# A change to a kernel

A Trainium2 kernel in raw Bass. Each change is traced through the code before it is run; then its result is given, and at the end why.

## The inputs

From the reference program:

~~~python
D_MODEL = 1024
BATCH = 1
SEQ = 256
DEPTH = 2
DEC_BATCH = 8
DEC_SEQ = 4
PAST_LEN = 2048
PAGE_SIZE = 128
POOL_WINDOWS = (2, 4, 8, 16)
N_POOL_GROUPS = len(POOL_WINDOWS)
POOL_GROUP = D_MODEL // 8
POOL_W = N_POOL_GROUPS * POOL_GROUP
POOL_STATE = max(POOL_WINDOWS) - 1
ATT_GROUPS = ((128, 1), (512, 4), (2048, 16))
N_ATT_GROUPS = len(ATT_GROUPS)
HEAD_DIM = 64
HEADS_PER_GROUP = D_MODEL // 128
N_ATT_HEADS = N_ATT_GROUPS * HEADS_PER_GROUP
GROUP_W = HEADS_PER_GROUP * HEAD_DIM
QKV_W = N_ATT_GROUPS * GROUP_W
ATT_OUT_W = GROUP_W
N_BRANCH = 2
IN_COLS = POOL_W + 3 * QKV_W + N_BRANCH * D_MODEL
Q_BLOCK = 128
ALIBI_MAX = 8.0
D_FF = ((8 * D_MODEL // 3 + 255) // 256) * 256
N_EXPERTS = 8
TOP_K = 2
D_FF_EXPERT = 7 * D_MODEL // 2
MOE_BLOCK_ROWS = 512
N_DENSE = (DEPTH + 1) // 2
N_MOE = DEPTH // 2
RMS_EPS = 1e-6
NEG_INF = -1e30
kernel_name = 'hybrid_pool_dilated_attn_decoder_step'
~~~

The reference program's inputs, by name, type and shape:

~~~text
x_prompt: float32 [1, 256, 1024]
x_sample: float32 [8, 4, 1024]
state_pool: float32 [2, 8, 15, 512]
cache_kv_g0: float32 [2, 8, 128, 2, 8, 64]
cache_kv_g1: float32 [2, 8, 512, 2, 8, 64]
cache_kv_g2: float32 [2, 8, 2048, 2, 8, 64]
norm_attn: float32 [2, 1024]
w_in: float32 [2, 1024, 7168]
q_norm: float32 [2, 64]
k_norm: float32 [2, 64]
w_pool: float32 [2, 4, 128, 128]
pool_scale: float32 [2, 512]
w_branch_pool: float32 [2, 512, 1024]
w_branch_attn: float32 [2, 512, 1024]
w_out: float32 [2, 1024, 1024]
norm_ffn: float32 [2, 1024]
w1_dense: float32 [1, 1024, 2816]
w3_dense: float32 [1, 1024, 2816]
w2_dense: float32 [1, 2816, 1024]
router_w: float32 [1, 1024, 8]
router_b: float32 [1, 8]
we_gate: float32 [1, 8, 1024, 3584]
we_up: float32 [1, 8, 1024, 3584]
we_down: float32 [1, 8, 3584, 1024]
~~~

## The kernel

This version passes the check below. Parts that the changes do not touch are left out, as marked.

~~~python
import numpy as np
from contextlib import ExitStack
import concourse.bass as bass
from concourse import mybir
from concourse.alu_op_type import AluOpType as ALU
F32 = mybir.dt.float32
I32 = mybir.dt.int32
U32 = mybir.dt.uint32
F32R = mybir.dt.float32r
ACT = mybir.ActivationFunctionType
AX = mybir.AxisListType
PART = 128
D = 1024
KT = D // PART
SEQ, DB, DS = 256, 8, 4
NS = DB * DS
T = SEQ + NS
# ... lines 18 to 32 left out
FF = 2816
FT = FF // PART
# ... lines 35 to 62 left out
    for at, g, d in ((0, 0, 2 * p - keys), (SEQ, 0, 2 * p + 1 - keys), (2 * SEQ, 1, 2 * (p - f)), (2 * SEQ + PART, 2, 2 * (p - f))):
# ... lines 64 to 102 left out
class Tally:
    def __init__(self, sem, layer, before=0):
        self.sem, self.layer, self.before = sem, layer, before
    def at(self, L, n):
        return self.before + L * self.layer + n
# ... lines 108 to 139 left out
    at = BH * (v - FIRST_STEP) + 2 * part
# ... lines 141 to 157 left out
def section_pre():
    return [(("gain", 0), None)] + [(("x", tt, hf), None) for tt in range(3) for hf in range(2)]
def column_job(n):
    return ("z", n) if n < 24 else ("zv", n - 24)
def section_attention():
# ... lines 163 to 198 left out
    js += [(("wo", c), (c,)) for c in range(KT)]
    return js
def section_dense():
    js = [(("ssq", 1), None)]
    for i in range(FT // 2):
        js += [((name, 2 * i + x), None) for name in ("fa", "fb") for x in range(2)]
# ... lines 205 to 233 left out
N_GAIN = 2 * KT + PG + 2
N_IN = (IN_COLS - 2 * D) // 256
N_CACHE = 2 * HB * (1 + 2 * BH)
N_MERGE = 3 * KT // 2 + KT // 2
N_ATT = N_IN + N_CACHE + N_MERGE
N_UP, N_DOWN = 2 * (FF // 256), FT // 2
# ... lines 240 to 244 left out
    at, out, held = 0, [], []
# ... lines 246 to 252 left out
        at = (at + n) % UNITS_HELD
# ... lines 254 to 263 left out
KINDS = chunk_kinds()
C_OF = [c for c, kind in enumerate(KINDS) if kind == "W"]
W_OF = {c: w for w, c in enumerate(C_OF)}
NW_LAYER, NW_ATT = len(C_OF), sum(kind == "W" for kind in KINDS[:N_ATT])
NW = NW_LAYER + NW_ATT
CACHE_ORDER = {c: n for n, c in enumerate(c for c, kind in enumerate(KINDS) if kind == "C")}
CACHE_CHUNK = list(CACHE_ORDER)
W_MERGE, W_BRANCH, W_OUT, W_UP, W_DOWN = N_IN, N_IN + KT, N_IN + 3 * KT // 2, NW_ATT, NW_ATT + N_UP
# ... lines 272 to 279 left out
def build(nc, io):
# ... lines 281 to 288 left out
    with ctx:
        sem = lambda name: ctx.enter_context(nc.semaphore(name))
# ... lines 291 to 294 left out
        def take(n, at=None):
# ... lines 296 to 341 left out
        gain = view(take(N_GAIN), N_GAIN)
# ... lines 343 to 350 left out
        xT = view(xT_at, KT, T)
# ... lines 352 to 358 left out
        rstd = view(take(T), T)
# ... lines 360 to 363 left out
        xn_split = split_view("xn_split", xs_at, 2, KT, T)
# ... lines 365 to 398 left out
        hid_split = split_view("hid_split", q_at, 2, FT, T)
        up_a = [view(p_at + T * i, T) for i in range(4)]
        hid = [view(p_at + T * (4 + i), T) for i in range(4)]
# ... lines 402 to 450 left out
        flag_sum = view(mtake(EXTRA), EXTRA)
        flags = view(mtake(3 * EXTRA), 3, EXTRA)
        flags_i = flags.bitcast(I32)
        def slot(c):
            return slots[c % RING]
        def expert_chunk(c):
            at, n, _ = E_CHUNKS[c]
            return view(ring_at + at, n)
        full = [sem(f"psum_full{b}") for b in range(8)]
        free = [sem(f"psum_free{b}") for b in range(8)]
        loaded = [sem(f"chunk_loaded{s}") for s in range(RING)]
        expert_loaded = [sem(f"expert_chunk_loaded{s}") for s in range(E_SEMS)]
        expert_used = sem("expert_chunk_used")
        xe_ready = sem("expert_rows_ready")
        xnh_ready = sem("token_rows_high_ready")
        xnl_ready = sem("token_rows_low_ready")
        router_zeroed = sem("router_pad_zeroed")
        router_scaled = sem("router_gains_applied")
        rows_copied = sem("router_rows_copied")
        rms_done = sem("token_rms_ready")
        rstd_done = sem("token_rstd_ready")
        raw_used = sem("cache_chunk_used")
        hi_ready = sem("chunk_high_ready")
        lo_ready = sem("chunk_low_ready")
        split_used = sem("split_chunk_used")
        small_loaded = sem("small_loaded")
        state_loaded = sem("state_loaded")
        wpool_loaded = sem("wpool_loaded")
        spread_loaded = sem("spread_table_loaded")
        moe_small = sem("moe_tables_loaded")
        ones_set = sem("constants_set")
# ... lines 482 to 488 stand in the diff
        hrstd_ready = Tally(sem("head_rstd_ready"), 2)
        xh_ready = Tally(sem("xn_high_ready"), 16)
        xl_ready = Tally(sem("xn_low_ready"), 16)
        zeroed = Tally(sem("sample_tiles_zeroed"), 4)
        filled = Tally(sem("queries_placed"), 16 * HB)
        bh_ready = Tally(sem("branches_high_ready"), 2)
        bl_ready = Tally(sem("branches_low_ready"), 2)
# ... lines 496 to 501 stand in the diff
        router_loaded = sem("router_loaded")
        max_ready = Tally(sem("max_ready"), 16)
        exp_ready = Tally(sem("exp_ready"), 16)
        rden_ready = Tally(sem("rden_ready"), 16)
        p_ready = Tally(sem("probs_ready"), 16 - 2 * ACT_SCALED)
        p_first = Tally(sem("first_probs_ready"), 2 * ACT_SCALED)
        scored = Tally(sem("cache_chunk_scored"), (NQ - 1) * HB)
        s_max = Tally(sem("s_max_ready"), HB)
        s_exp = Tally(sem("s_exp_ready"), HB)
        s_rden = Tally(sem("s_rden_ready"), HB)
        s_p = Tally(sem("s_probs_ready"), HB)
        merged_ready = Tally(sem("merged_ready"), KT)
        u_stored = sem("u_rows_stored")
        v_stored = sem("v_rows_stored")
        k_stored = [sem(f"k_stored{i}") for i in range(K_HOMES)]
        copied = sem("state_copied")
        y_stored = sem("y_stored")
        route = sem("routing_steps")
        gap_done = sem("gap_exp_ready")
        flags_ready = sem("flags_ready")
        m_hot = sem("onehot_ready")
        x_hot = sem("extra_onehot_ready")
        combined = sem("all_combined")
        pad_zeroed = sem("token_pad_zeroed")
        class Sec:
            def __init__(self, where, base, start=None):
                self.where, self.base, self.start = where, base, start
            def bank(self, job):
                return self.where[job][0]
            def ps(self, job):
                return psum[:, self.bank(job), :]
# ... lines 533 to 535 left out
            def wait_full(self, e, job):
                b, u = self.where[job]
                e.wait_ge(full[b], self.base(b) + u + 1)
            def wait_read(self, e, job):
                b, u = self.where[job]
                e.wait_ge(free[b], self.base(b) + u + 2)
            def wait_before(self, e, bank):
                e.wait_ge(free[bank], self.base(bank) + self.start[bank] + 1)
            def freed(self, instruction, job):
                instruction.then_inc(free[self.where[job][0]], 1)
# ... lines 546 to 602 left out
        def _(e):
# ... lines 604 to 651 left out
            def send_dense():
                for i in range(FT // 2):
# ... lines 654 to 662 left out
            e.wait_ge(split_used, NW_LAYER + W_OUT)
# ... lines 664 to 703 left out
        def _(e):
# ... lines 705 to 723 left out
            def ssq_tile(L, S, k):
                if k == 0:
                    S.wait_free(e, ("ssq", 1))
                e.wait_ge(sq_ready.sem, sq_ready.at(L, 8 + k + 1))
                mm(S.ps(("ssq", 1))[:, 0:T], ones, work[:, k, :], k == 0, k == KT - 1,
                   full[S.bank(("ssq", 1))] if k == KT - 1 else None)
            def router_tile(k):
# ... lines 731 to 734 left out
                att_sec(1).wait_read(e, ("wo", k))
                mm(prep.ps(job)[0:RPAD, 0:T], router[:, k, :], xT[:, k, :], k == 0, k == KT - 1, mixed=True)
# ... lines 737 to 742 left out
            def project(S, job, w, rhs, n=KT, normed=None, merged=None):
                S.wait_free(e, job)
                for k in range(n):
                    if normed is not None:
                        e.wait_ge(xl_ready.sem, normed + k + 1)
# ... lines 748 to 760 left out
            pre.wait_free(e, ("gain", 0))
            turn(pre.ps(("gain", 0))[:, 0:LAYERS * N_GAIN], gain_raw[0:LAYERS * N_GAIN, :], full[pre.bank(("gain", 0))])
            e.wait_ge(ones_set, 3)
            xn_parts = [xn_split[:, 0], xn_split[:, 1]]
            def attention(L):
# ... lines 766 to 807 left out
                            mm(S.ps(("S", v, he))[:, at:at + w], tile_tokens(qT[p, 4 * g + j, 0:SEQ], qt),
                               tile_tokens(keys, qt) if g else keys, True, True,
                               full[S.bank(("S", v, he))] if g == G - 1 else None)
                for c in range(PG):
                    column_tile(("u", c), c, xl_ready.at(L, 0) if c == 0 else None)
# ... lines 813 to 969 left out
                        project(S, (f"g{n % 2}", n // 2 * 2 + x), lambda a, k: w[:, a, k, 128 * x:128 * (x + 1)], xn_parts)
                        if (n, x) == (KT - 1, 0):
                            gather_heads(1)
                    done.append(split_used)
                for kind, n in V_STEPS:
                    if kind == "V":
                        cache_values(n)
                        continue
                    gates(n)
                    if n == 0:
                        turn_s_probs(1)
                    elif n == EX0_GATE:
                        gather_heads(0)
                for i in range(KT // 2):
                    w = chunk(L, W_BRANCH + i).rearrange("p a (b k n) -> p a b k n", b=2, k=4)
                    for x in range(2):
                        for b in range(2):
                            if (i, x) == (0, 0):
                                e.wait_ge(bl_ready.sem, bl_ready.at(L, b + 1))
                            project(S, (("pb", "ab")[b], 2 * i + x), lambda a, k: w[:, a, b, k, 128 * x:128 * (x + 1)],
                                    [branch_split[b][:, a] for a in range(2)], 4)
                    done.append(split_used)
                for c in range(KT):
                    w = chunk(L, W_OUT + c // 2).rearrange("p a (k n) -> p a k n", k=KT)
                    project(S, ("wo", c), lambda a, k: w[:, a, k, 128 * (c % 2):128 * (c % 2 + 1)], merged_split,
                            merged=ml_ready.at(L, 0) if c == 0 else None)
                    if c % 2 == 1:
                        done.append(split_used)
                    if c >= 1 and L == 0:
                        ssq_tile(0, dense_sec, c - 1)
                    elif c >= 1:
# ... lines 1001 to 1013 stand in the diff
                    e.wait_ge(hl_ready, f + 1)
                    for n in range(KT):
                        job = ("fd", n)
                        if f == 0:
                            S.wait_free(e, job)
                        mm3(S.ps(job)[:, 0:T], [w[:, a, f % 2, 128 * n:128 * (n + 1)] for a in range(2)],
                            [hid_split[:, a, f, :] for a in range(2)], f == 0, f == FT - 1,
                            full[S.bank(job)] if f == FT - 1 else None)
                    if f % 2 == 1:
                        done.append(split_used)
            attention(0)
            ffn()
            attention(1)
            P = prep
            def turn_tokens(tt, hf):
                job, (a, n) = ("xt", tt, hf), TT[tt]
                P.wait_free(e, job)
                for i in range(4):
                    turn(P.ps(job)[0:n, 128 * i:128 * (i + 1)], xT[:, 4 * hf + i, a:a + n], full[P.bank(job)] if i == 3 else None)
            turn_tokens(0, 0)
            router_tile(KT - 1)
            assert not done
            turn_tokens(1, 0)
            P.wait_free(e, ("lt", 0))
            e.wait_ge(rows_copied, 2)
            for tt in range(3):
                turn(P.ps(("lt", 0))[:, 2 * RPAD * tt:2 * RPAD * (tt + 1)], rows_raw[0:2 * RPAD, 128 * tt:128 * (tt + 1)],
                     full[P.bank(("lt", 0))] if tt == 2 else None)
            for tt, hf in ((2, 0), (0, 1), (1, 1), (2, 1)):
                turn_tokens(tt, hf)
            e.wait_ge(route, R_CHOSEN)
# ... lines 1045 to 1182 left out
        def _(e):
            def copy(S, job, out, in_):
                S.wait_full(e, job)
                S.freed(e.activation(out, in_, ACT.Copy), job)
            def square(S, name, k):
                S.wait_read(e, (name, k))
                e.activation(work[:, k, :], xT[:, k, :], ACT.Square).then_inc(sq_ready.sem, 1)
            def norm(L, S, i, w, after=None):
                for k in range(KT if i == 0 else 0):
                    if after is not None:
                        square(after, "fd", k)
                    else:
                        e.activation(work[:, k, :], xT[:, k, :], ACT.Square).then_inc(sq_ready.sem, 1)
# ... lines 1196 to 1198 left out
                S.freed(e.activation(rms, S.ps(("ssq", i))[:, 0:T], ACT.Sqrt, bias=eps[:, 0:1], scale=1.0 / D), ("ssq", i))
                if i == 1:
                    split_high(L, w)
            def split_high(L, w):
# ... lines 1203 to 1206 left out
                e.activation(w_split[gw % SRING][:, 0, :], view(slot(c), CH), ACT.Copy).then_inc(hi_ready, 1)
            def split_norm(L, i):
                for k in range(KT):
                    e.wait_ge(xn_ready.sem, xn_ready.at(L, 8 * i + k + 1))
                    e.activation(xn_split[:, 0, k, :], xn[:, k, :], ACT.Copy).then_inc(xh_ready.sem, 1)
# ... lines 1212 to 1225 left out
            def attention(L):
# ... lines 1227 to 1230 left out
                split_norm(L, 0)
# ... lines 1232 to 1235 left out
                def scale(u):
                    e.wait_ge(rden_ready.sem, rden_ready.at(L, u + 1))
                    e.activation(probs[u % 4], probs[u % 4], ACT.Copy, scale=stats[:, 32 + u:33 + u]).then_inc(p_first.sem, 1)
                split_high(L, 2)
                for n in range(37):
# ... lines 1241 to 1243 left out
                    if 0 <= c < 24:
# ... lines 1245 to 1248 left out
                        S.freed(e.activation(qT[:, c, :] if c < 12 else kT[:, c - 12, :], S.ps(("z", c))[:, 0:T], ACT.Copy),
# ... lines 1250 to 1256 left out
                    if c in (13, 25):
                        job = ("hs", (c - 13) // 12)
                        S.wait_full(e, job)
                        S.freed(e.activation(head_rms[:, job[1], :], S.ps(job)[:, 0:T], ACT.Sqrt,
                                             bias=eps[:, 0:1], scale=1.0 / HD), job)
# ... lines 1262 to 1271 left out
                scale(0)
                scale(1)
                for v in range(NU + 1):
# ... lines 1275 to 1281 left out
                            copy(S, ("T", v, he), probsT[he], S.ps(("T", v, he)))
                    if v + 1 < ACT_SCALED:
                        for he in range(2):
                            scale(2 * (v + 1) + he)
                e.wait_ge(v_stored, 16 * len(K_STORES) * (L + 1))
                for m in range(REST, HB * NT):
                    cache_copy(m)
                    if m == NT + EXP_AT:
                        sample_exp(e, L, 0)
                    if m == NT + PT_AT + 2:
                        place_probs(e, L, S, 0)
                    if m == HB * NT - 11:
                        split_high(L, W_MERGE)
                sample_exp(e, L, 1)
                for n in range(KT):
                    split_high(L, W_MERGE + n + 1)
                    for x in range(2):
                        job = (f"g{n % 2}", n // 2 * 2 + x)
                        S.wait_full(e, job)
                        S.freed(e.activation(gate[2 * job[1] + n % 2], S.ps(job)[:, 0:T], ACT.Sigmoid), job)
                        if (n, x) == (KT - 1, 0):
                            S.wait_read(e, ("ex", 1))
                            e.activation(branch_split[1][:, 0], attT, ACT.Copy).then_inc(bh_ready.sem, 1)
                    if n == 0:
                        place_probs(e, L, S, 1)
                    elif n == 2:
                        S.wait_read(e, ("yp", PG - 1))
                        e.activation(branch_split[0][:, 0], poolT, ACT.Copy).then_inc(bh_ready.sem, 1)
                for i in range(KT // 2):
                    split_high(L, W_BRANCH + i + 1)
                    for c in ((2 * i - 2, 2 * i - 1) if i else ()):
                        merge_high(e, L, c)
                for c in range(KT - 2, KT):
                    merge_high(e, L, c)
                if L == 1:
                    e.activation(warm, eps, ACT.Sqrt)
# ... lines 1318 to 1323 stand in the diff
                e.activation(merged_split[0][:, c, :], merged[:, c, :], ACT.Copy).then_inc(mh_ready.sem, 1)
            def sample_exp(e, L, half):
                e.wait_ge(s_max.sem, s_max.at(L, half + 1))
                flat = s_probs[half].rearrange("p g k -> p (g k)")
                e.activation(flat, flat, ACT.Exp, bias=stats[:, half:half + 1],
                             accum_out=stats[:, 16 + half:17 + half]).then_inc(s_exp.sem, 1)
            def place_probs(e, L, S, half):
                job = ("pt", half)
                S.wait_full(e, job)
                e.wait_ge(zeroed.sem, zeroed.at(L, 4))
                ps = S.ps(job)
                e.activation(sp_all[half].rearrange("p b r -> p (b r)"), ps[:, 0:128], ACT.Copy)
                for g in (1, 2):
                    one = view(sp_at[half] + ROWS + 512 * (g - 1), 512)
                    r = e.activation(strided(one, 0, (128, BH), (32 + H, DS), (1, H)),
                                     ps[:, 128 * g:128 * (g + 1)].rearrange("p (b t h) -> p b t h", b=BH, t=DS), ACT.Copy)
                S.freed(r, job)
# ... lines 1341 to 1347 stand in the diff
                for i in range(FT // 2):
                    if i >= 1:
                        split_high(0, W_UP + 2 * i + 1)
# ... lines 1351 to 1360 stand in the diff
                hidden_high(FT - 1)
                for w in range(W_DOWN + 2, NW_LAYER):
                    split_high(0, w)
                split_high(1, 0)
            attention(0)
            ffn()
            attention(1)
            P = prep
            def token_rows(tt, hf):
                n, job = TT[tt][1], ("xt", tt, hf)
                copy(P, job, x_tok[0:n, tt, 512 * hf:512 * (hf + 1)], P.ps(job)[0:n])
            def token_high(tt, hf):
                n, cols = TT[tt][1], slice(512 * hf, 512 * (hf + 1))
                e.activation(xn_tok[0:n, 0, tt, cols], x_tok[0:n, tt, cols], ACT.Copy, scale=rstd_tok[0:n, tt:tt + 1])\
                    .then_inc(xnh_ready, 1)
            for tt in range(2):
                token_rows(tt, 0)
            P.wait_full(e, ("lt", 0))
            e.activation(rms_tok, P.ps(("lt", 0))[:, 0:6 * RPAD].rearrange("p (t c) -> p t c", t=3)[:, :, RPAD], ACT.Sqrt,
                         bias=eps[:, 0:1], scale=1.0 / D).then_inc(rms_done, 1)
            token_rows(2, 0)
            e.wait_ge(split_used, NW)
            e.wait_ge(rstd_done, 1)
            e.wait_ge(pad_zeroed, 1)
            for hf in range(2):
                for tt in range(3):
                    if hf == 1:
                        token_rows(tt, 1)
                    P.wait_read(e, ("xt", tt, hf))
                    token_high(tt, hf)
            def evict_four(S, q, k):
                job = ("xa", q, k)
                S.wait_full(e, job)
                S.freed(e.activation(xe_all[:, 4 * q:4 * q + 4, k, :], S.ps(job)[:, 0:4 * SLOTS].rearrange("p (x s) -> p x s", x=4),
                                     ACT.Copy, scale=gain[:, KT + k:KT + k + 1]), job)
            evict_four(P, 0, 0)
            def item(i, seq, kind):
                I = item_sec(seq, kind)
                ahead = kind in ("first", "steady")
                def silu(g, r):
                    job = ("eg", g, r)
                    I.wait_full(e, job)
                    I.freed(e.activation(m_sig[r][:, 0:EW[g]], I.ps(job)[:, 0:EW[g]], ACT.Silu), job)
# ... lines 1404 to 1410 left out
                if kind == "first":
                    e.wait_ge(route, R_GAP)
                    e.activation(gap_exp[:, :, 0], gap[:, :, 0], ACT.Exp).then_inc(gap_done, 1)
                for r in range(SB):
                    silu(0, r)
                for r in range(SB):
                    hidden_turned(0, r)
                for r in range(SB):
                    I.wait_read(e, ("eu", 0, r))
                    silu(1, r)
                for r in range(SB):
                    hidden_turned(1, r)
                for r in range(SB):
                    I.wait_read(e, ("gst", r))
                    I.wait_full(e, ("ed", r // 2))
                    e.activation(ye_split[:, 0, r, :], I.ps(("ed", r // 2))[:, 256 * (r % 2):256 * (r % 2 + 1)], ACT.Copy,
                                 scale=gate_slot[:, r:r + 1]).then_inc(eh_ready, 1)
            through_items(e, item)
            through_extras(e, item)
        @block.vector
        def _(e):
            def copy(S, job, out, in_):
                S.wait_full(e, job)
                S.freed(e.tensor_copy(out, in_), job)
            def split_low(L, w):
                c, gw = C_OF[w], L * NW_LAYER + w
                e.wait_ge(hi_ready, gw + 1)
                s = w_split[gw % SRING]
                e.tensor_tensor(s[:, 1, :], view(slot(c), CH), s[:, 0, :].bitcast(F32), ALU.subtract).then_inc(lo_ready, 1)
            def norm(L, S, i, w):
                if i == 0:
                    split_low(L, w)
# ... lines 1443 to 1449 stand in the diff
                    if k >= 1:
                        e.wait_ge(xh_ready.sem, xh_ready.at(L, 8 * i + k))
                        e.tensor_tensor(xn_split[:, 1, k - 1, :], xn[:, k - 1, :], xn_split[:, 0, k - 1, :].bitcast(F32),
                                        ALU.subtract).then_inc(xl_ready.sem, 1)
                if i == 1:
                    split_low(L, w)
            def add_to_x(S, name, tiles):
                for c in tiles:
                    job = (name, c)
                    S.wait_full(e, job)
                    S.freed(e.tensor_tensor(xT[:, c, :], xT[:, c, :], S.ps(job)[:, 0:T], ALU.add), job)
            def wait_x(S, name):
                for c in range(KT):
                    S.wait_read(e, (name, c))
            for b in range(8):
                e.sem_inc(free[b], 1)
            e.sem_inc(expert_used, N_EXPERT)
            e.sem_inc(x_hot, 3 * NE)
            e.sem_inc(xe_ready, NE)
            for tt, (a, n) in enumerate(TT):
                for hf in range(2):
                    job = ("x", tt, hf)
                    copy(pre, job, xT[:, 4 * hf:4 * hf + 4, a:a + n],
                         pre.ps(job).rearrange("p (k t) -> p k t", k=4)[:, :, 0:n])
            copy(pre, ("gain", 0), gains, pre.ps(("gain", 0))[:, 0:LAYERS * N_GAIN])
            pre.wait_read(e, ("gain", 0))
            pre.wait_read(e, ("x", 2, 1))
            u_all = uflat[:, :, 16 + SEQ:].rearrange("p g (b s) -> p g b s", b=DB)
            def attention(L):
                S = att_sec(L)
                at = 0
                for count in (KT, KT, PG, 1, 1):
                    r = e.tensor_copy(gain[:, at:at + count], gains[:, LAYERS * at + L * count:LAYERS * at + (L + 1) * count])
# ... lines 1483 to 1485 left out
                e.tensor_scalar(q_gain, gain[:, N_GAIN - 2:N_GAIN - 1], HD ** -0.5, None, ALU.mult).then_inc(gain_ready.sem, 1)
                e.wait_ge(gain_ready.sem, gain_ready.at(L, 2))
                if L == 0:
                    split_low(0, 0)
                norm(L, S, 0, 1)
                e.wait_ge(ones_set, 3 + L)
                for c in range(PG):
                    if c == 2:
                        split_low(L, 2)
# ... lines 1495 to 1499 left out
                    S.freed(e.tensor_copy(u_all[:, c, :, STATE:], ps[:, SEQ:T].rearrange("p (b t) -> p b t", b=DB)), job)
                def mean(g):
# ... lines 1502 to 1504 left out
                    e.tensor_tensor(first_mean, w[:, 16:32], inv_count[:, g, :], ALU.mult).then_inc(mean_ready.sem, 1)
                    e.scalar_tensor_tensor(out=pooled[:, g, 16:SEQ], in0=w[:, 32:16 + SEQ], scalar=1.0 / WINDOWS[g],
                                           in1=uflat[:, g, 32:16 + SEQ], op0=ALU.mult, op1=ALU.subtract)
                    e.scalar_tensor_tensor(
                        out=pooled[:, g, SEQ:T].rearrange("p (b t) -> p b t", b=DB),
                        in0=w[:, 16 + SEQ:UW].rearrange("p (b s) -> p b s", b=DB)[:, :, STATE:], scalar=1.0 / WINDOWS[g],
                        in1=u_all[:, g, :, STATE:], op0=ALU.mult, op1=ALU.subtract)
                    e.wait_ge(mean_ready.sem, mean_ready.at(L, 2 * g + 1))
                    e.tensor_tensor(pooled[:, g, 0:16], first_mean, uflat[:, g, 16:32], ALU.subtract)\
                        .then_inc(mean_ready.sem, 1)
                def biased(u):
# ... lines 1516 to 1519 left out
                    for g in range(G):
                        at, w = BLOCK_AT[g], BLOCK_W[g]
                        table = SEQ * qt if g == 0 else 2 * SEQ + PART * (g - 1)
                        r = e.scalar_tensor_tensor(out=p[:, at:at + w], in0=dist[:, table:table + w],
                                                   scalar=-float(SLOPES[g, 2 * j + he]), in1=S.ps(job)[:, at:at + w],
                                                   op0=ALU.mult, op1=ALU.add)
                    S.freed(r, job)
# ... lines 1527 to 1532 left out
                for n in range(37):
                    c = n - 1
                    factors_first = c in KEY_FACTORS_AT
                    if n % 2 == 0 and n // 2 + 3 < N_IN and not factors_first:
                        split_low(L, n // 2 + 3)
# ... lines 1538 to 1544 left out
                    for job in AFTER.get(c, []):
                        kind, i = job[0:2]
                        if kind == "bc":
                            S.wait_full(e, job)
                            S.wait_read(e, ("z", i))
                            t, g = (qT[:, i, :], q_gain) if i < 12 else (kT[:, i - 12, :], gain[:, N_GAIN - 1:N_GAIN])
                            S.freed(e.scalar_tensor_tensor(out=t, in0=t, scalar=g, in1=S.ps(job)[:, 0:T],
                                                           op0=ALU.mult, op1=ALU.mult), job)
# ... lines 1553 to 1556 left out
                        elif kind == "st":
# ... lines 1558 to 1561 left out
                            S.freed(r, job)
                        elif kind == "yp":
                            S.wait_full(e, job)
                            S.freed(e.tensor_scalar(poolT[:, i, :], S.ps(job)[:, 0:T], gain[:, 16 + i:17 + i], None, ALU.mult), job)
# ... lines 1566 to 1571 left out
                    if factors_first and n % 2 == 0 and n // 2 + 3 < N_IN:
                        split_low(L, n // 2 + 3)
# ... lines 1574 to 1600 left out
                def softmax_bias(half):
# ... lines 1602 to 1606 left out
                    S.freed(e.tensor_tensor(p[:, :, 128:160], s[:, :, 128:160], bias_new[:, half], ALU.add), job)
# ... lines 1608 to 1610 left out
                def softmax_scale(half):
# ... lines 1612 to 1615 left out
                    e.tensor_scalar(flat, flat, stats[:, 32 + half:33 + half], None, ALU.mult).then_inc(s_p.sem, 1)
                def new_probs(half):
                    copy(S, ("pn", half), sp_new[half][0:NS], S.ps(("pn", half))[0:NS, 0:G * 128].rearrange("p (g r) -> p g r", g=G))
                def own_columns(half):
                    S.wait_full(e, ("OS", half))
                    S.freed(e.tensor_tensor(o_own, own_head, S.ps(("OS", half)), ALU.mult), ("OS", half))
# ... lines 1622 to 1625 left out
                for m in range(REST, HB * NT):
# ... lines 1627 to 1636 left out
                    if m == HB * NT - 8:
                        split_low(L, W_MERGE)
                softmax_bias(1)
                softmax_scale(1)
                def branch_low(b, src):
                    e.wait_ge(bh_ready.sem, bh_ready.at(L, b + 1))
                    e.tensor_tensor(branch_split[b][:, 1], src, branch_split[b][:, 0].bitcast(F32), ALU.subtract)\
                        .then_inc(bl_ready.sem, 1)
                def merge_low(c):
                    e.wait_ge(mh_ready.sem, mh_ready.at(L, c + 1))
                    e.tensor_tensor(merged_split[1][:, c, :], merged[:, c, :], merged_split[0][:, c, :].bitcast(F32), ALU.subtract)\
                        .then_inc(ml_ready.sem, 1)
                for n in range(KT):
                    if n == EX0_GATE:
                        own_columns(0)
                    if n == KT - 1:
                        own_columns(1)
                    split_low(L, W_MERGE + n + 1)
                    if n == 0:
                        new_probs(1)
                    elif n == 3:
                        branch_low(0, poolT)
                    elif n == EX0_GATE + 1:
                        sample_out(0)
                sample_out(1)
                branch_low(1, attT)
                for i in range(KT // 2):
                    split_low(L, W_BRANCH + i + 1)
                    for c in (2 * i, 2 * i + 1):
                        for b in range(2):
                            n = (2 * c + b) % 4
                            job = (("pb", "ab")[b], c)
                            if c >= 2:
                                e.wait_ge(merged_ready.sem, merged_ready.at(L, c - 1))
                            S.wait_read(e, (f"g{b}", c))
                            S.wait_full(e, job)
                            S.freed(e.tensor_tensor(prod[n], gate[2 * c + b], S.ps(job)[:, 0:T], ALU.mult), job)
                        if c >= 2:
# ... lines 1675 to 1684 stand in the diff
                norm(0, S, 1, W_UP + 1)
# ... lines 1686 to 1696 stand in the diff
                    split_low(0, w)
                split_low(1, 0)
                add_to_x(S, "fd", range(KT))
                wait_x(S, "fd")
            attention(0)
            ffn()
            attention(1)
            P = prep
            e.memset(rows_raw[0:2 * RPAD, T:], 0.0).then_inc(rows_copied, 1)
            P.wait_full(e, ("rl", 0))
            P.freed(e.tensor_copy(rows_raw[0:2 * RPAD, 0:T], P.ps(("rl", 0))[0:2 * RPAD, 0:T]), ("rl", 0))
            P.wait_read(e, ("rl", 0))
            e.sem_inc(rows_copied, 1)
            e.wait_ge(rms_done, 1)
            e.reciprocal(rstd_tok, rms_tok).then_inc(rstd_done, 1)
            e.wait_ge(rstd_done, 1)
            def token_low(tt, hf):
                n, cols = TT[tt][1], slice(512 * hf, 512 * (hf + 1))
                e.wait_ge(xnh_ready, 3 * hf + tt + 1)
                e.scalar_tensor_tensor(out=xn_tok[0:n, 1, tt, cols], in0=x_tok[0:n, tt, cols], scalar=rstd_tok[0:n, tt:tt + 1],
                                       in1=xn_tok[0:n, 0, tt, cols].bitcast(F32), op0=ALU.mult, op1=ALU.subtract)\
                    .then_inc(xnl_ready, 1)
            steps = {"n": 0}
            def step(instruction, wait=True):
                instruction.then_inc(route, 1)
                steps["n"] += 1
                if wait:
                    e.wait_ge(route, steps["n"])
            P.wait_full(e, ("lt", 0))
            e.wait_ge(router_loaded, 32)
            for tt in range(3):
                step(e.scalar_tensor_tensor(out=logits[:, tt, :], in0=P.ps(("lt", 0))[:, 2 * RPAD * tt:2 * RPAD * tt + NE],
                                            scalar=rstd_tok[:, tt:tt + 1], in1=router_bias, op0=ALU.mult, op1=ALU.add), tt == 2)
# ... lines 1730 to 1736 left out
            for n, hit in enumerate((hit1, hit2)):
                for tt in range(3):
                    step(e.tensor_scalar(hit[:, tt, :], places[:, 0:NE], best_f[:, tt, n:n + 1], real[:, tt:tt + 1],
                                         ALU.is_equal, ALU.mult), tt == 2)
            step(e.tensor_tensor(chosen, hit1, hit2, ALU.add))
            assert steps["n"] == R_CHOSEN
            step(e.tensor_tensor(gap, best[:, :, 1:2], best[:, :, 0:1], ALU.subtract))
# ... lines 1744 to 1750 left out
            def gates_of():
# ... lines 1752 to 1754 left out
                step(e.tensor_tensor(gate2, gap_exp, gate1, ALU.mult))
                for hit, gv, out in ((hit1, gate1, gate_a), (hit2, gate2, gate_b)):
                    for tt in range(3):
                        step(e.tensor_scalar(out[:, tt, :], hit[:, tt, :], gv[:, tt, :], None, ALU.mult), tt == 2)
                for b in range(BLOCKS):
                    step(e.tensor_tensor(of_block(gate_of, b), gate_a, gate_b, ALU.add), b == BLOCKS - 1)
            for tt in range(3):
                job = ("pos", tt)
                P.wait_full(e, job)
                P.freed(e.scalar_tensor_tensor(out=place_1[:, tt, :], in0=P.ps(job)[:, 0:NE], scalar=1.0,
                                               in1=chosen[:, tt, :], op0=ALU.add, op1=ALU.mult), job)
# ... lines 1766 to 1775 left out
            def evict_four(S, q, k):
                job = ("xa", q, k)
                S.wait_full(e, job)
                S.freed(e.tensor_scalar(xe_all[:, 4 * q:4 * q + 4, k, :], S.ps(job)[:, 0:4 * SLOTS].rearrange("p (x s) -> p x s", x=4),
                                        gain[:, KT + k:KT + k + 1], None, ALU.mult), job)
# ... lines 1781 to 1793 left out
            step(e.tensor_tensor_scan(flag_sum[0:1, :], ones[0:1, 0:EXTRA], flag_f[0:1, :], float(NE), ALU.mult, ALU.add))
            step(e.tensor_copy(flags_i[0:1, 0, :], flag_f[0:1, :]), False)
            step(e.tensor_copy(flags_i[0:1, 2, :], flag_sum[0:1, :]), False)
            e.tensor_tensor(flags_i[0:1, 1, :], flag_sum[0:1, :], flag_f[0:1, :], ALU.subtract).then_inc(flags_ready, 1)
            def item(i, seq, kind):
# ... lines 1799 to 1801 left out
                def gates():
                    for tt in range(3):
                        e.tensor_scalar(gated[:, tt, :], places, at_item(slot_of, tt, at), at_item(gate_of, tt, at),
                                        ALU.is_equal, ALU.mult).then_inc(m_hot, 1)
                def take_gates(r):
# ... lines 1807 to 1810 left out
                    I.freed(e.tensor_reduce(gate_slot[:, r:r + 1], g, AX.X, ALU.max), job)
                def ye_low(r):
                    job = ("ed", r // 2)
                    e.wait_ge(eh_ready, SB * seq + max(r + 1, 2))
                    low = e.scalar_tensor_tensor(out=ye_split[:, 1, r, :], in0=I.ps(job)[:, 256 * (r % 2):256 * (r % 2 + 1)],
                                                 scalar=gate_slot[:, r:r + 1], in1=ye_split[:, 0, r, :].bitcast(F32),
                                                 op0=ALU.mult, op1=ALU.subtract)
                    if r in (1, 2):
                        I.freed(low, job)
                def add_rows(name, tt):
                    n = TT[tt][1]
                    for x4 in range(4):
# ... lines 1823 to 1825 left out
                        I.freed(e.tensor_tensor(x, x, I.ps(job)[0:n, 0:256], ALU.add), job)
                def hidden(g, r):
# ... lines 1828 to 1830 left out
                    I.freed(e.tensor_tensor(m_h[r][:, 0:EW[g]], m_sig[r][:, 0:EW[g]], I.ps(job)[:, 0:EW[g]], ALU.mult), job)
                if kind == "extra":
                    one_hots(0, at, x_hot)
                    for n in range(2):
                        job = ("xe", n)
                        I.wait_full(e, job)
                        for k in range(4):
                            r = e.tensor_scalar(xe_all[:, 0, 4 * n + k, :], I.ps(job)[:, SLOTS * k:SLOTS * (k + 1)],
                                                gain[:, KT + 4 * n + k:KT + 4 * n + k + 1], None, ALU.mult)
                        I.freed(r, job)
# ... lines 1841 to 1875 left out
        def _(e):
# ... lines 1877 to 1882 left out
            def attention(L):
# ... lines 1884 to 1888 left out
                if L == 1:
                    e.wait_ge(router_loaded, 32)
                    e.wait_ge(gain_ready.sem, gain_ready.at(1, 2))
                    for k in range(KT):
                        e.tensor_scalar(router[:, k, :], router[:, k, :], gain[:, KT + k:KT + k + 1], 1.0, ALU.mult, ALU.mult)\
# ... lines 1894 to 1926 left out
                def scale(u):
                    e.wait_ge(rden_ready.sem, rden_ready.at(L, u + 1))
                    e.tensor_scalar(probs[u % 4], probs[u % 4], stats[:, 32 + u:33 + u], 1.0,
                                    ALU.mult, ALU.mult).then_inc(p_ready.sem, 1)
                e.wait_ge(zeroed.sem, zeroed.at(L, 1))
                for he in range(2):
                    place_queries(e, 0, he)
                    e.wait_ge(filled.sem, filled.at(L, 8 * he + 8))
                for u in range(2 * ACT_SCALED, 2 * NU):
                    scale(u)
                S.wait_read(e, ("O", NU - 1))
                e.wait_ge(v_stored, 16 * len(K_STORES) * (L + 1))
                for a in sp_at:
                    e.memset(view(a + ROWS, 1024), 0.0).then_inc(zeroed.sem, 1)
                e.memset(stats[:, 46:47], 0.0).then_inc(zeroed.sem, 1)
                e.wait_ge(zeroed.sem, zeroed.at(L, 4))
                S.wait_full(e, ("ss", 0))
                place_queries(e, 1, 0)
                for c in range(KT):
                    if c == 0:
                        S.wait_full(e, ("ss", 1))
                    for b in range(2):
                        S.wait_read(e, (("pb", "ab")[b], c))
                    e.tensor_tensor(merged[:, c, :], prod[(2 * c) % 4], prod[(2 * c + 1) % 4], ALU.add)\
                        .then_inc(merged_ready.sem, 1)
                S.wait_read(e, ("wo", KT - 1))
                if L == 1:
                    e.memset(xn_tok[:, :, 2, :].bitcast(F32), 0.0).then_inc(pad_zeroed, 1)
            def store_rows(L, g, tt, kv, rows, signal):
                a, n = TT[tt]
                if kv == 1 and g and tt < 2:
                    dst = io[f"kv{g}_prompt"][L, 0, :, kv].rearrange("(a r) h d -> r a (h d)", r=2)[tt]
                elif tt == 2:
                    dst = io[f"kv{g}_sample"][L].rearrange("b t v h d -> (b t) v (h d)")[:, kv]
                else:
                    keep = min(SPAN[g], SEQ)
                    a -= SEQ - keep
# ... lines 1964 to 1973 stand in the diff
            attention(0)
            ffn()
            attention(1)
_INS = ["x_prompt", "x_sample", "state_pool", "cache_kv_g0", "cache_kv_g1", "cache_kv_g2", "norm_attn", "w_in", "q_norm",
        "k_norm", "w_pool", "pool_scale", "w_branch_pool", "w_branch_attn", "w_out", "norm_ffn", "w1_dense", "w3_dense",
        "w2_dense", "router_w", "router_b", "we_gate", "we_up", "we_down"]
_OUTS = [("y_prompt", (1, SEQ, D)), ("y_sample", (DB, DS, D)), ("pool_prompt", (LAYERS, 1, STATE, POOL_W)),
         ("pool_sample", (LAYERS, DB, STATE, POOL_W))]
for _g in range(G):
    _OUTS += [(f"kv{_g}_prompt", (LAYERS, 1, min(SPAN[_g], SEQ), 2, H, HD)), (f"kv{_g}_sample", (LAYERS, DB, DS, 2, H, HD))]
def kernel(**inputs):
    import concourse.bacc as bacc
    from concourse.bass_utils import run_bass_kernel_spmd
    nc = bacc.Bacc("TRN2", target_bir_lowering=False, num_devices=1)
    const_a, const_m, spread = shape_constants()
    arrays = {"in_" + n: np.ascontiguousarray(inputs[n]) for n in _INS}
    arrays["in_const_a"], arrays["in_const_m"], arrays["in_spread"] = const_a, const_m, spread
    io = {n[3:]: nc.dram_tensor(n, a.shape, mybir.dt.from_np(a.dtype), kind="ExternalInput").ap() for n, a in arrays.items()}
    for name, shape in _OUTS:
        io[name] = nc.dram_tensor("out_" + name, shape, F32, kind="ExternalOutput").ap()
    build(nc, io)
    r = run_bass_kernel_spmd(nc, [arrays], core_ids=[0])
    return tuple(r.results[0]["out_" + name] for name, _ in _OUTS)
~~~

## The check

Each version is built for the chip and then run in the instruction-level simulator with its race detector on. The run must end, and the outputs must be finite and agree with the reference within bounds. A version can fail by a data race, a semaphore race, a deadlock, NaN or inf, wrong values, a read of memory that it has not written, or a refusal by the build. The simulator fills memory that was never written with NaN and refuses most reads of bytes that still belong to an earlier tile. The race detector takes semaphore waits and drains, with what follows from them, as order. Queue order serves between TensorE's matmuls and transposes, except in the row-tile case below; on another engine it does not order a compute instruction's write after an earlier compute instruction's read, whatever the distance. It also counts as data races, when nothing orders them, two engines on one PSUM bank and 32-partition quadrant, reads included; two matmuls from different row tiles of one tiling mode into one bank and quadrant; and two Pool instructions in which different Q7 cores both read or both write the same 16 partitions, the cores being counted from each operand's start partition. A wait on an engine's compute instruction covers its earlier compute instructions. Most reads of SBUF or PSUM bytes last written under another tensor's name are refused, padding included.

## Change 1, to the kernel above

~~~diff
--- before.py
+++ after.py
@@ -482,7 +482,7 @@
         gain_ready = Tally(sem("gain_ready"), 2)
         sq_ready = Tally(sem("squares_ready"), 16)
         rstd_ready = Tally(sem("rstd_ready"), 2)
-        xn_ready = Tally(sem("xn_ready"), 16)
+        xn_ready = Tally(sem("xn_ready"), KT)
         win_ready = Tally(sem("window_ready"), 1 + 2 + 3 + 4)
         mean_ready = Tally(sem("mean_ready"), 2 * PG)
         hsq_ready = Tally(sem("head_squares_ready"), 24)
@@ -496,6 +496,8 @@
         mh_ready = Tally(sem("merged_high_ready"), KT)
         ml_ready = Tally(sem("merged_low_ready"), KT)
         hh_ready = sem("hidden_high_ready")
+        silu_ready = sem("up_silu_ready")
+        up_scaled = sem("up_scaled")
         hl_ready = sem("hidden_low_ready")
         eh_ready = sem("expert_high_ready")
         gains_loaded = sem("gains_loaded")
@@ -1001,13 +1003,14 @@
                         router_tile(c - 1)
             def ffn():
                 S = dense_sec
-                ssq_tile(0, S, KT - 1)
                 for i in range(FT // 2):
                     for b in range(2):
                         w = chunk(0, W_UP + 2 * i + b).rearrange("p a (k n) -> p a k n", k=KT)
                         for x in range(2):
                             project(S, (("fa", "fb")[b], 2 * i + x), lambda a, k: w[:, a, k, 128 * x:128 * (x + 1)], xn_parts,
                                     normed=xl_ready.at(0, KT) if (i, b, x) == (0, 0, 0) else None)
+                            if (i, b, x) == (0, 0, 0):
+                                ssq_tile(0, S, KT - 1)
                         done.append(split_used)
                 for f in range(FT):
                     w = chunk(0, W_DOWN + f // 2).rearrange("p a (f n) -> p a f n", f=2)
@@ -1318,6 +1321,10 @@
                 for k in range(KT):
                     if k in (0, 1, 3) or (k, L) == (5, 0):
                         split_high(L, W_OUT + (k + 3) // 2)
+                    if L == 0:
+                        S.wait_read(e, ("wo", k))
+                        e.activation(xn_split[:, 0, k, :], xT[:, k, :], ACT.Copy, scale=gain[:, KT + k:KT + k + 1])\
+                            .then_inc(xh_ready.sem, 1)
                     square(S, "wo", k)
             def merge_high(e, L, c):
                 e.wait_ge(merged_ready.sem, merged_ready.at(L, c + 1))
@@ -1341,7 +1348,6 @@
             def ffn():
                 S = dense_sec
                 norm(0, S, 1, W_UP + 1)
-                split_norm(0, 1)
                 def hidden_high(f):
                     S.wait_read(e, ("fb", f))
                     e.activation(hid_split[:, 0, f, :], hid[f % 4], ACT.Copy).then_inc(hh_ready, 1)
@@ -1351,10 +1357,8 @@
                         hidden_high(2 * i - 2)
                         hidden_high(2 * i - 1)
                     for f in (2 * i, 2 * i + 1):
-                        if f >= 4:
-                            S.wait_read(e, ("fb", f - 4))
-                        S.wait_full(e, ("fa", f))
-                        S.freed(e.activation(up_a[f % 4], S.ps(("fa", f))[:, 0:T], ACT.Silu), ("fa", f))
+                        S.wait_read(e, ("fa", f))
+                        e.activation(up_a[f % 4], up_a[f % 4], ACT.Silu).then_inc(silu_ready, 1)
                     split_high(0, W_UP + 2 * i + 2)
                 split_high(0, W_DOWN + 1)
                 hidden_high(FT - 2)
@@ -1443,7 +1447,7 @@
                 S.wait_read(e, ("ssq", i))
                 e.reciprocal(rstd, rms).then_inc(rstd_ready.sem, 1)
                 e.wait_ge(rstd_ready.sem, rstd_ready.at(L, i + 1))
-                for k in range(KT + 1):
+                for k in range(KT + 1 if i == 0 else 0):
                     if k < KT:
                         e.scalar_tensor_tensor(out=xn[:, k, :], in0=xT[:, k, :], scalar=gain[:, 8 * i + k:8 * i + k + 1],
                                                in1=rstd, op0=ALU.mult, op1=ALU.mult).then_inc(xn_ready.sem, 1)
@@ -1675,10 +1679,19 @@
                             merge_low(c - 2)
                 for c in (KT - 2, KT - 1):
                     merge_low(c)
-                for i in range(KT // 2):
-                    if W_OUT + i + 1 < NW_ATT + (L == 0):
-                        split_low(L, W_OUT + i + 1)
-                    add_to_x(S, "wo", (2 * i, 2 * i + 1))
+                def raw_low(k):
+                    e.wait_ge(xh_ready.sem, xh_ready.at(0, KT + k + 1))
+                    e.scalar_tensor_tensor(out=xn_split[:, 1, k, :], in0=xT[:, k, :], scalar=gain[:, KT + k:KT + k + 1],
+                                           in1=xn_split[:, 0, k, :].bitcast(F32), op0=ALU.mult, op1=ALU.subtract)\
+                        .then_inc(xl_ready.sem, 1)
+                for c in range(KT):
+                    if c % 2 == 0 and W_OUT + c // 2 + 1 < NW_ATT + (L == 0):
+                        split_low(L, W_OUT + c // 2 + 1)
+                    add_to_x(S, "wo", (c,))
+                    if L == 0 and c >= 1:
+                        raw_low(c - 1)
+                if L == 0:
+                    raw_low(KT - 1)
                 wait_x(S, "wo")
             def ffn():
                 S = dense_sec
@@ -1686,11 +1699,14 @@
                 for i in range(FT // 2):
                     if i >= 1:
                         split_low(0, W_UP + 2 * i + 1)
+                    for f in (2 * i, 2 * i + 1):
+                        S.wait_full(e, ("fa", f))
+                        S.freed(e.tensor_tensor(up_a[f % 4], rstd, S.ps(("fa", f))[:, 0:T], ALU.mult), ("fa", f))
                     split_low(0, W_UP + 2 * i + 2)
                     for f in (2 * i, 2 * i + 1):
                         if f >= 4:
                             e.wait_ge(hl_ready, f - 3)
-                        S.wait_read(e, ("fa", f))
+                        e.wait_ge(up_scaled, f + 1)
                         S.wait_full(e, ("fb", f))
                         S.freed(e.tensor_tensor(hid[f % 4], up_a[f % 4], S.ps(("fb", f))[:, 0:T], ALU.mult), ("fb", f))
                 for w in range(W_DOWN + 1, NW_LAYER):
@@ -1964,10 +1980,14 @@
                     dst = io[f"kv{g}_prompt"][L, 0, a:a + n, kv].rearrange("t h d -> t (h d)")
                 e.dma_start(dst, rows[0:n, :]).then_inc(signal, 16)
             def ffn():
-                for f in range(FT):
-                    e.wait_ge(hh_ready, f + 1)
-                    e.tensor_tensor(hid_split[:, 1, f, :], hid[f % 4], hid_split[:, 0, f, :].bitcast(F32), ALU.subtract)\
-                        .then_inc(hl_ready, 1)
+                for i in range(FT // 2):
+                    for f in (2 * i, 2 * i + 1):
+                        e.wait_ge(silu_ready, f + 1)
+                        e.tensor_tensor(up_a[f % 4], up_a[f % 4], rstd, ALU.mult).then_inc(up_scaled, 1)
+                    for f in (2 * i, 2 * i + 1):
+                        e.wait_ge(hh_ready, f + 1)
+                        e.tensor_tensor(hid_split[:, 1, f, :], hid[f % 4], hid_split[:, 0, f, :].bitcast(F32), ALU.subtract)\
+                            .then_inc(hl_ready, 1)
                 for c in range(KT):
                     dense_sec.wait_read(e, ("fd", c))
                 e.memset(uflat, 0.0).then_inc(ones_set, 1)
~~~

### Trace

1. Hunks in order.
- Semaphores: `xn_ready` goes to 8 per layer. `silu_ready` and `up_scaled` are new.
- TensorE: the last `ssq_tile` moves behind the `("fa", 0)` project.
- ScalarE, end of attention, L == 0: writes `xn_split[:, 0, k]` as x times gain and increments `xh_ready`.
- ScalarE ffn: `split_norm(0, 1)` goes. Silu now works in place in `up_a`, waits for the read of `("fa", f)`, and increments `silu_ready`.
- VectorE norm: for i == 1 no `xn` is written.
- VectorE, end of attention: adds go one tile at a time, and `raw_low` writes `xn_split[:, 1, k]`.
- VectorE ffn: `up_a = rstd * psum`, which frees the fa bank. The hid product waits `up_scaled`.
- Pool ffn: multiplies `up_a` by `rstd`, then does the low parts as before, in pairs.

2. Arithmetic. Columns of xn are x·gain·rstd, with rstd per token, and tokens are the free axis of the PSUM result. The new path gives silu(rstd·A)·rstd·B, which equals the old product. `gain[:, KT + k]` is the old `gain[:, 8 * i + k]` at i = 1. `rstd` is held as [128, T], as the old use shows. Values agree up to rounding.

3. Counts. Does `xn_ready` match? Layer 0 gives 8 (i = 0 only) and layer 1 waits `at(1, k+1)` = 9..16, given by its eight increments. `xh_ready`: 8 from `split_norm(0, 0)`, 8 from the new copies, so 16 in layer 0. `raw_low` waits `at(0, 9..16)`. `xl_ready`: 8 plus 8, and the project waits 9..16. All agree. Uses of `xn_ready` in left-out lines cannot be checked.

4. Can ScalarE overwrite `xn_split[0, k]` while it is read? The gates projections read it on TensorE before `("wo", 0)`. ScalarE does `S.wait_read(e, ("wo", k))`: VectorE freed it after the full signal, and matmuls complete in program order (the Trainium skill, the TensorE page). VectorE's own reads of the high part in `norm` i = 0 come before that free. `raw_low` waits `xh_ready`, and behind that the same matmul. Closed for this tensor. Whether `merged_split`, read by later wo tiles, shares bytes with `xs_at` depends on left-out layout lines. The printed code indexes it as two separate tensors, `merged_split[0][:, c, :]`, unlike the one-piece `xn_split`. No overlap is shown.

5. RAW of `xT` on VectorE: does `raw_low(k)` see the add's result? A same-engine read needs a wait. `raw_low` waits `xh_ready` 8+k+1, and ScalarE reached that increment only after `wait_read(("wo", k))`, the increment of that very add. Closed. The gain columns were written long before on VectorE, and ScalarE's wait on a later VectorE free covers them. The rewrite in attention(1) follows the ffn, after the fd adds, behind TensorE and `xl_ready`/`xh_ready`. Closed.

6. Can the wo loop deadlock? ScalarE: k = 0 splits W_OUT+1, k = 1 W_OUT+2, k = 3 W_OUT+3, k = 5 W_OUT+4 = W_UP. VectorE: c = 0, 2, 4, 6 take the lows of the same. Taking a tight ring of two: the split at k = 5 needs W_OUT+2 used, marked after `("wo", 5)` and able to ride on `ssq_tile(4)`, which needs square 4, issued before k = 5. VectorE at c = 5 waits `xh_ready` 13, the copy k = 4, also before it. At c = 6 it waits the split at k = 5, then adds wo 6, then `raw_low(5)`. At c = 7, `raw_low(6)`, then `raw_low(7)`. No cycle. For L = 1 the split condition never holds at c = 6, as before.

7. Moved `ssq_tile`. Does `("fa", 0)` need anything that waits for rstd? It needs chunk W_UP (split at k = 5 / c = 6), `xl_ready` 9..16 and a free bank. None depends on ssq. The W_UP+1 split sits behind ssq in ScalarE's `norm`, but TensorE needs it only at `("fb", 0)`, after ssq. The ssq group stays open across fa 0. Were they in one bank, `wait_free` of fa 0 would wait for the ssq free and hang. `section_dense` lists ssq first and fa 0 next; the allotment is left out, but consecutive entries in one of eight banks would have stalled every section's overlap. With separate banks, `first_mm` clears only its own bank (the Trainium skill, PSUM page). No fault is shown.

8. `up_a` at first trips. VectorE writes `up_a[0]` after `rstd_ready` and fa 0 full. The ssq chain covers ScalarE's squares, and the full covers TensorE and what it waited for, including Pool's merges. The old writer started at about the same point, but the actual cover is these waits. The rstd wait covers VectorE's own earlier work.

9. `up_a` reuse: is VectorE's write for f = 2i ordered after its own read for f−4? Queue order does not serve. At iteration i VectorE first does `split_low(0, W_UP + 2i + 1)`, waiting `hi_ready`. ScalarE issued that split in iteration i, after iteration i−1's `hidden_high(2i−4)` and `hidden_high(2i−3)`, each with `S.wait_read(e, ("fb", ...))`. Take i = 2: split W_UP+5 follows hidden_high(0) and (1), which waited for the frees of fb 0 and fb 1, the products reading `up_a[0]` and `up_a[1]`. Writes for f = 4, 5 are therefore ordered. At i = 10, f = 20, 21 are covered by hidden_high(16), (17). Pool's write for f−4 was waited through `up_scaled`. Closed.

10. Chain inside one f: VectorE write frees fa; ScalarE `wait_read` then Silu in place; `silu_ready` f+1; Pool multiplies, `up_scaled` f+1; VectorE product. Each hop has a wait. Pool's read of `rstd` follows VectorE's reciprocal through the same chain. Its next rewrite in attention(1) follows VectorE's waits to `up_scaled` 22. Pool operands are SBUF only, both from partition 0; legal. Two-stage increments come each from one engine, so there is no semaphore race. `free[b]` increments remain one per use, serialised by full.

11. Deadlock in ffn. Iteration i: VectorE scales 2i, 2i+1, then waits the split W_UP+2i+2, which ScalarE issues after both Silus; they need only those scales. On a ring of two that split also needs chunk 2i used, which can ride on the first fb 2i matmul, whose chunk low is already done. Product f waits `hl_ready` f−3, from Pool's iteration i−2, and `up_scaled` from Pool's iteration i, which first finishes lows of 2i−2, 2i−1. Those need hidden_high in ScalarE's iteration i, ahead of its Silus, depending on VectorE's iteration i−1. Last trip i = 10: split W_UP+22 = W_DOWN, needed by fd 0, same pattern. Pool's lows 20, 21 need hidden_high(20), (21), which follow the loop. No cycle. `hid[f % 4]` rewrites remain under `hl_ready`.

12. Build rules. `scale=gain[...]` on a Copy and `scalar_tensor_tensor` with a pointer scalar occur elsewhere in the same forms. The PSUM operand of the new tensor_tensor is single. Two more semaphores are added; a full count cannot be formed from the printed lines.

13. Weighing: no printed line yields a fault. The riskiest new access is VectorE's write to `up_a[f % 4]` over its own earlier read, closed by `e.wait_ge(hi_ready, gw + 1)` in `split_low` behind ScalarE's `S.wait_read(e, ("fb", f))`. The residue is the unseen layout under `xs_at`, where a shared `merged_split` would be a data race. The forecast is a pass.

Verdict before the run: it passes the check (chance of passing: 77 in 100).

### Result

The version passed the check. It also gave the right result on a Trainium2 chip.

## Why change 1 passed

A near version deadlocked:

~~~text
DeadlockException: Deadlock detected!
simulate(): machine quiescent with 22 timeline(s) still parked — deadlock:
  core 0 I-19068: parked on SemWait { wait: SyncWait { sync_type: semaphore, id: 109, ant_name: Some("psum_free1"), wait_mode: sem_ge_imm, wait_value: Some(45), wait_reg: None }, receive_overhead_ns: 8 }
  core 0 I-20938: parked on SemWait { wait: SyncWait { sync_type: semaphore, id: 154, ant_name: Some("chunk_high_ready"), wait_mode: sem_ge_imm, wait_value: Some(39), wait_reg: None }, receive_overhead_ns: 7 }
[cut]
~~~

From that version to this one:

~~~diff
--- before.py
+++ after.py
@@ -1700,8 +1700,8 @@
                     if i >= 1:
                         split_low(0, W_UP + 2 * i + 1)
-                    split_low(0, W_UP + 2 * i + 2)
                     for f in (2 * i, 2 * i + 1):
                         S.wait_full(e, ("fa", f))
                         S.freed(e.tensor_tensor(up_a[f % 4], rstd, S.ps(("fa", f))[:, 0:T], ALU.mult), ("fa", f))
+                    split_low(0, W_UP + 2 * i + 2)
                     for f in (2 * i, 2 * i + 1):
                         if f >= 4:
~~~

The easiest place to break is VectorE's order in `ffn`. ScalarE now runs `S.wait_read(e, ("fa", f))` before each in-place Silu, and only after both Silus does it issue `split_high(0, W_UP + 2 * i + 2)`. VectorE alone frees the fa bank, through `S.freed(e.tensor_tensor(up_a[f % 4], rstd, ...), ("fa", f))`. This version puts that loop before `split_low(0, W_UP + 2 * i + 2)`, so the frees precede the wait on `hi_ready`.

The near version has the split first. At i = 0 it waits for `gw + 1`. With N_IN = 20 and N_MERGE = 16, W_UP is 36, so the chunk is 38 and the wait value is 39: exactly the printed `chunk_high_ready` wait of 39. ScalarE raises it only past `wait_read(("fa", 0))`, likely the printed `psum_free1` wait of 45 (the message names no engine; a TensorE `wait_free` could look alike). The free is queued behind VectorE's wait, which closes the cycle.

The rule is from the code: each engine runs its waits in program order. Data order also holds: VectorE's rewrite of `up_a[f % 4]` follows its own read through `split_low(0, W_UP + 2 * i + 1)`, which waits for a split behind ScalarE's `S.wait_read(e, ("fb", f))` for f − 4.

The trace in hindsight. The forecast was right. Step 11 decided it: "the split W_UP+2i+2, which ScalarE issues after both Silus; they need only those scales" is the dependence that the near version violates. Steps 4 and 7 rested on left-out lines: the placement of `merged_split` against `xn_split`, and the banks of `("ssq", 1)` and `("fa", 0)`; the latter was argued from an assumed allotment. Step 3 left hidden uses of `xn_ready` open, and step 12 the semaphore total. The pass settles these for the simulator and build. The chip run gave the right result. Step 6 assumed a ring of two.

To carry over. When an engine that used to free a PSUM bank hands that job to another engine, check that the new one frees it before any wait on work which the old engine issues only after seeing the bank freed.
